# A change to a kernel

A Trainium2 kernel in raw Bass. Each change is traced through the code before it is run; then its result is given, and at the end why.

## The inputs

From the reference program:

~~~python
D_MODEL = 1024
BATCH = 1
SEQ = 1024
DEPTH = 1
GLA_HEADS = 4
GLA_DK = 64
GLA_DV = 128
GLA_KEY_W = GLA_HEADS * GLA_DK
GLA_VAL_W = GLA_HEADS * GLA_DV
GLA_GATE_RANK = 16
GLA_GATE_NORMALIZER = 16.0
GLA_CHUNK = 64
POOL_GROUPS = 4
POOL_WINDOWS = (2, 4, 8, 16)
POOL_W = D_MODEL // 2
POOL_GW = POOL_W // POOL_GROUPS
IN_WIDTHS = (GLA_KEY_W, GLA_KEY_W, GLA_VAL_W, GLA_VAL_W, GLA_GATE_RANK, POOL_W, D_MODEL, D_MODEL)
D_IN = sum(IN_WIDTHS)
N_GROUPS = 4
EXPERTS_PER_GROUP = 8
N_EXPERTS = N_GROUPS * EXPERTS_PER_GROUP
TOP_K_IN_GROUP = 2
D_EXPERT = 256
MOE_BLOCK = 128
NORM_EPS = 1e-6
MIX_WIDTH = D_MODEL
CONV_WIDTH = MIX_WIDTH // 2
ATTN_HEADS = 8
HEAD_DIM = (MIX_WIDTH - CONV_WIDTH) // ATTN_HEADS
ATTN_WIDTH = ATTN_HEADS * HEAD_DIM
CONV_K = 3
DILATED_CONFIGS = ((128, 1), (512, 4), (2048, 16))
Q_BLOCK = 128
NUM_BUCKETS = 32
MAX_DISTANCE = 1024
EPS = 1e-6
NEG = -1e30
_drawn_inputs = setup_inputs
def setup_inputs(seed=0):
    out = dict(first_inputs(seed))
    for name, value in second_inputs(seed + 1).items():
        if name != "x":
            out[name + "_2"] = value
    return out
def setup_inputs(seed=0):
    import zlib
    import numpy as np
    out = dict(_drawn_inputs(seed))
    spreads = {}
    factors = {'b_router_group': 7.763,
     'b_router_expert': 3.416,
     'conv_b_2': 8.0,
     'q_norm_w_2': 8.0,
     'k_norm_w_2': 8.0,
     'rel_bias_2': 3.091}
    for name, (base, spread) in spreads.items():
        noise = np.random.default_rng([zlib.crc32(name.encode()), seed]).standard_normal(out[name].shape)
        drawn = base * np.exp(spread * noise) if base else spread * noise
        out[name] = __import__('jax').numpy.asarray(drawn.astype(out[name].dtype))
    for name, factor in factors.items():
        out[name] = (out[name] * factor).astype(out[name].dtype)
    return out
~~~

## The kernel

This version passes the check below. Parts that the changes do not touch are left out, as marked.

~~~python
import numpy as np
import concourse.bass as bass
from concourse import mybir
F32 = mybir.dt.float32
F32R = mybir.dt.float32r
BF16 = mybir.dt.bfloat16
I32 = mybir.dt.int32
U32 = mybir.dt.uint32
ALU = mybir.AluOpType
ACTF = mybir.ActivationFunctionType
AX_X = mybir.AxisListType.X
P = 128
T = 1024
D = 1024
NT = T // P
# ... lines 16 to 24 left out
NU = 64
TERMS = ((0, 0), (0, 1), (1, 0))
def constants():
    p = np.arange(P)
    c = {}
    c["ident"] = np.eye(P, dtype=np.float32)
    same = (p[:, None] // 64) == (p[None, :] // 64)
    c["cumtri"] = (same & (p[:, None] <= p[None, :])).astype(np.float32)
    c["blk"] = (same / 64.0).astype(np.float32)
    c["upper"] = (p[:, None] < p[None, :]).astype(np.float32)
    c["ones"] = np.ones((P, P), np.float32)
    inv = np.zeros((4, 16), np.float32)
    for g in range(4):
        inv[g] = 1.0 / np.minimum(np.arange(16) + 1.0, float(2 << g))
    c["inv"] = np.broadcast_to(inv.reshape(1, 64), (P, 64))
    c["iota"] = np.broadcast_to(np.arange(P, dtype=np.float32), (P, P))
    c["base"] = np.broadcast_to(np.arange(32, dtype=np.float32) * 128.0, (P, 32))
    n = np.arange(16)
    c["tok"] = (1.0 + p[:, None] + 128.0 * (n // 2)[None, :] + 1024.0 * (n % 2)[None, :]).astype(np.float32)
    order = ["ident", "cumtri", "blk", "upper", "ones", "inv", "iota", "base", "tok"]
    at, n = {}, 0
    for k in order:
        at[k] = (n, c[k].shape[1])
        n += c[k].shape[1]
    table = np.concatenate([np.ascontiguousarray(c[k], dtype=np.float32) for k in order], axis=1)
    mask = (same & (p[:, None] <= p[None, :])).astype(np.int32)
    def bucket(rel):
        n = np.abs(rel)
        nf = np.maximum(n, 1).astype(np.float32)
        large = 8 + (np.log(nf / np.float32(8)) / np.float32(np.log(1024 / 8)) * np.float32(8)).astype(np.int32)
        return np.where(rel > 0, 16, 0) + np.where(n < 8, n, np.minimum(large, 15))
    da = np.arange(NGA) - 191
    m = np.arange(NGB) - 255
    mult = np.concatenate([(np.abs(da) <= 64).astype(int), (np.abs(m) <= 64).astype(int) + (m % 4 == 0)])
    off = np.concatenate([da, 4 * m])
    onehot = (bucket(off)[None, :] == np.arange(32)[:, None]).astype(np.float32)
    extra = np.where(mult == 0, NEG, np.log(np.maximum(mult, 1))).astype(np.float32)
    back = np.concatenate([np.arange(NGA)[::-1], NGA + np.arange(NGB)[::-1]])
    onehot, extra = onehot[:, back].copy(), extra[back]
    extra = np.broadcast_to(extra, (8, NGA + NGB)).copy()
    return at, table, mask, onehot, extra
def fa(ap, dims):
    return bass.AP(ap.tensor, ap.offset, [list(ap.ap[0])] + [list(d) for d in dims])
def flat(ap):
    return ap.rearrange("p b n -> p (b n)")
class Mute:
    def call(self, *a, **kw):
        return self
    matmul = transpose = activation = tensor_tensor = tensor_scalar = scalar_tensor_tensor = tensor_copy = call
    memset = reciprocal = copy_predicated = max = max_index = tensor_reduce = tensor_tensor_reduce = call
    dma_start = indirect_dma_start = then_inc = wait_ge = call
class Count:
    def __init__(self, nc, name, step):
        self.sem = nc.alloc_semaphore(name)
        self.step, self.n, self.value = step, 0, {}
class Tile:
    def __init__(self, k, name, pieces, slot, raw, hi, lo, after):
        tag = "_".join(str(x) for x in name)
        self.name, self.pieces, self.sem, self.after = name, pieces, f"w{slot}", after
        self.landed = (self.sem, (name, len(pieces) - 1))
        self.kk = max(p[1] for p in pieces)
        self.cc = max(p[3] for p in pieces)
        self.raw, self.hi, self.lo = raw, hi, lo
class Kernel:
    def __init__(self, nc, a, out, at):
        self.nc, self.a, self.out, self.ct = nc, a, out, at
        self.base = (nc.sbuf_base + 31) // 32 * 32
        self.count = {}
        self.dry = True
        self.ps = nc.alloc_psum_tensor("ps", [P, 8, 512], F32)
        self.banks, self.had, self.holder = {}, {}, [None] * 8
        self.nbank, self.kept = 0, set()
        self.empties = {("inc", c): ("state_made", ("state", min(4 * c + 4, 15))) for c in range(4)}
        self.empties["lg",] = ("route_vector", ("routed", NT - 1))
        self.empties["rk",] = ("rows_vector", "overflow_known")
        self.tile = {}
        constants_and_vectors(self)
        block_one(self)
        experts(self)
        block_two(self)
    def sb(self, name, shape, dt, off):
        return self.nc.alloc_sbuf_tensor_at(name, shape, dt, offset=self.base + off)
    def dram(self, name, shape, dt=F32):
        return self.nc.dram_tensor(name, shape, dt).ap()
    def cs(self, name):
        n, m = self.ct[name]
        return self.cst[:, n:n + m]
    def hit(self, name, key=None, step=1):
        if name not in self.count:
            self.count[name] = Count(self.nc, name, step)
        c = self.count[name]
        c.n += step
        if self.dry:
            c.value[key] = c.n
        assert key is None or c.value[key] == c.n, (name, key)
        return c.sem, step
    def dma(self, name, key=None):
        return self.hit(name, key, 16)
    def at(self, name, key=None):
        if self.dry:
            return None, 0
        return self.count[name].sem, self.count[name].value[key]
    def newest(self, name):
        return self.count[name].sem, self.count[name].n
    def counted(self):
        self.dry = False
        for c in self.count.values():
            c.n = 0
    def bank(self, key, n=0):
        if key not in self.banks:
            while self.nbank % 8 + n > 8 or any(self.nbank % 8 + j in self.kept for j in range(n)):
                self.nbank += 1
            self.put(key, self.nbank % 8, n)
            self.nbank += n
        return self.banks[key]
    def put(self, key, b, n):
        if key not in self.banks:
            self.banks[key] = b
            self.had[key] = list(dict.fromkeys(x for x in self.holder[b:b + n] if x is not None))
            self.holder[b:b + n] = [key] * n
        return self.banks[key]
    def emptied(self, key):
        if self.dry:
            return []
        return [self.at(*self.empties[x]) if x in self.empties else
                self.at("act_emptied" if x in self.count["act_emptied"].value else "dve_emptied", x) for x in self.had[key]]
    def add_tile(self, name, pieces, slot, raw, hi, lo, after=None):
        self.tile[name] = Tile(self, name, pieces, slot, raw, hi, lo, after)
def col_tile(w, c0, width=256):
    src = w[:, c0:c0 + width].rearrange("(k p) n -> p k n", p=P)
    return [(0, src.shape[1], 0, width, src)]
def part_bufs(k, name, raw, hi, lo):
    return ([k.sb(f"{name}_raw{i}", [P, 8, 256], F32, o) for i, o in enumerate(raw)],
            [k.sb(f"{name}_hi{i}", [P, 8, 256], F32R, o) for i, o in enumerate(hi)],
            [k.sb(f"{name}_lo{i}", [P, 8, 256], F32R, o) for i, o in enumerate(lo)])
def part_views(k, name, places):
    first = min(places)
    t = k.sb(name, [P, (max(places) - first) // 4 + 2048], F32R, first)
    return [fa(t[:, (x - first) // 4:(x - first) // 4 + 1], [(256, 8), (1, 256)]) for x in places]
def both(a, b, c):
    return bass.AP(a.tensor, a.offset + 256 * c, [list(a.ap[0]), [b.offset - a.offset, 2], [1, 256]])
def constants_and_vectors(k):
    sb = k.sb
    ncst = k.a["c_table"].shape[1]
    k.cst = sb("cst", [P, ncst], F32, 0)
    o = 4 * ncst
    k.cmask = sb("cmask", [P, P], I32, o)
    k.upb = sb("upb", [P, P], BF16, o + 512)
    k.oneb = sb("oneb", [P, P], BF16, o + 768)
# ... lines 174 to 192 left out
def block_one(k):
# ... lines 194 to 245 left out
    after = [("full", ends[19])] + [("full", ends[20])] * 3
# ... lines 247 to 254 left out
    k.rank = sb("rank", [P, NT, 2], F32, pers + 576)
# ... lines 256 to 266 left out
    k.brb = sb("brb", [P, 36], F32, pers + 1280)
# ... lines 268 to 277 left out
    k.L = rt("L", [P, NT, 32])
# ... lines 279 to 287 left out
    k.Mb = rt("Mb", [P, NT, 32], BF16)
    k.Cb = rt("Cb", [P, NT + 1, 32], BF16)
# ... lines 290 to 468 left out
def tensor_idle(k, pe, name, count, bank=None):
    key = ("idle", name)
    bk = k.bank(key, 1) if bank is None else k.put(key, bank, 1)
    k.empties[key] = ("idled", name)
    for t in k.emptied(key):
        pe.wait_ge(*t)
    for _ in range(count):
        ins = pe.matmul(k.ps[:, bk, 0:P], k.ident, k.ident, start=True, stop=True)
    ins.then_inc(*k.hit("idled", name))
# ... lines 478 to 615 left out
def tensor_gla(k, pe):
    def rows(c, i):
        key = ("r", c, i)
        if i == 0:
            pe.wait_ge(*k.at("w_lo", ("A", 15 + c)))
        k.put(key, (2 * i + c) % 3 if i < 2 else c, 1)
        for t in k.emptied(key):
            pe.wait_ge(*t)
        product_tokens(k, pe, key, ("A", 15 + c), lambda x, d: k.H1[x][:, d, i * P:(i + 1) * P]).then_inc(*k.hit("full", key))
# ... lines 625 to 631 left out
    rows(0, 0)
    tensor_scores(k, pe, 0)
    for i in range(NT):
        if i == 0 or i == NT - 2:
            rows(0, i + 1)
        if i < 2 or i == NT - 1:
            rows(1, i)
# ... lines 639 to 650 left out
def tensor_pool(k, pe, g):
    key = ("pm", g)
    bk = k.put(key, (0, 2, 4, 0)[g], 2)
    for t in k.emptied(key):
        pe.wait_ge(*t)
    pe.wait_ge(*k.at("gate_vector", ("pooled", g)))
    for half in range(2):
        ins = pe.matmul(k.ps[:, bk + half, :], k.poolw[:, g, :], k.uT[g][:, 16 + half * 512:528 + half * 512], start=True, stop=True)
    ins.then_inc(*k.hit("full", key))
def tensor_scores(k, pe, i):
    key = ("st", i)
    sb_ = k.put(key, 3, 2)
    for t in k.emptied(key):
        pe.wait_ge(*t)
    for h in range(4):
        hp, hl = h // 2, h % 2
        ins = pe.matmul(k.ps[:, sb_ + hl, hp * P:(hp + 1) * P], k.kT[hl * 64:hl * 64 + 64, hp, i * P:(i + 1) * P],
                        k.qT[hl * 64:hl * 64 + 64, hp, i * P:(i + 1) * P], start=True, stop=True)
    ins.then_inc(*k.hit("full", key))
def tensor_gla_out(k, pe, i):
    key = ("o", i)
    ob = k.put(key, 5, 2)
    for t in k.emptied(key):
        pe.wait_ge(*t)
    pe.wait_ge(*k.at("dve_emptied", ("st", i)))
    pe.wait_ge(*k.at("state_made", ("state", 2 * i + 1)))
    for h in range(4):
        hp, p0 = h // 2, (h % 2) * 64
        bk, col = ob + h % 2, (h // 2) * P
        pe.matmul(k.ps[:, bk, col:col + P], k.STm[i % 2][:, h, :], k.vt[:, i, h * P:(h + 1) * P], start=True, stop=False,
                  skip_group_check=True)
        for cc in range(2):
            c = 2 * i + cc
            if c == 0:
                continue
            ins = pe.matmul(k.ps[cc * 64:cc * 64 + 64, bk, col:col + P], k.qT[p0:p0 + 64, hp, c * 64:c * 64 + 64],
                            k.Sx[p0:p0 + 64, hp, c, :], start=False, stop=(cc == 1), skip_group_check=True)
    ins.then_inc(*k.hit("full", key))
def tensor_gla_turn(k, pe, i):
    key = ("ot", i)
    tb = k.put(key, 7, 1)
    for t in k.emptied(key):
        pe.wait_ge(*t)
    pe.wait_ge(*k.at("dve_emptied", ("o", i)))
    for h in range(4):
        ins = pe.transpose(k.ps[:, tb, h * P:(h + 1) * P], k.osc[i % 2][:, h * P:(h + 1) * P], k.ident)
    ins.then_inc(*k.hit("full", key))
def last_half(name, h):
    return (name, 7) if h else (name, 7, "first")
def tensor_branches(k, pe):
    k.nbank = 2
    for tt in range(4):
        name = ("A", 17 + tt)
        pe.wait_ge(*k.at("w_lo", name))
        for mm in range(2):
            m = 2 * tt + mm
            for t in k.bank(("bg", m), 2) * 0 or k.emptied(("bg", m)):
                pe.wait_ge(*t)
            for h in range(2):
                if m == 0:
                    pe.wait_ge(*k.at("dve_emptied", ("ot", 4 * h + 3)))
                ins = product_channels(k, pe, ("bg", m), name, mm * P, (k.ohi, k.olo), 4, parts=((512 * h, 512),))
            ins.then_inc(*k.hit("full", ("bg", m)))
            if m == 0:
                pe.wait_ge(*k.at("dve_emptied", ("pm", 3)))
            for t in k.bank(("bp", m), 2) * 0 or k.emptied(("bp", m)):
                pe.wait_ge(*t)
            if m < 7:
                product_channels(k, pe, ("bp", m), name, mm * P, (k.mhi, k.mlo), 4, k0=4).then_inc(*k.hit("full", ("bp", m)))
            else:
                for h in range(2):
                    product_channels(k, pe, ("bp", m), name, mm * P, (k.mhi, k.mlo), 4, k0=4,
                                     parts=((512 * h, 512),)).then_inc(*k.hit("full", last_half("bp", h)))
def tensor_out(k, pe):
    def out_proj(i, tt):
        key = ("op", i, tt)
        for n in ((1, 2) if tt == 2 else (tt,)):
            pe.wait_ge(*k.at("w_lo", ("O", n)))
        for t in k.bank(key, 1) * 0 or k.emptied(key):
            pe.wait_ge(*t)
        def lhs(x, c):
            if tt == 0 and x == 0 and (i == 0 or (i == 4 and c == 7)):
                pe.wait_ge(*k.at("lo_made", last_half("merged_lo", i // 4) if c == 7 else ("merged_lo", c)))
            return (k.ghi, k.glo)[x][:, c, i * P:(i + 1) * P]
        if tt == 2:
            ins = product_pair(k, pe, key, (("O", 1), ("O", 2)), lhs)
        else:
            ins = product_tokens(k, pe, key, ("O", tt), lhs)
        ins.then_inc(*k.hit("full", key))
    keep = [k.bank((x,), 1) for x in ("lg", "rk", "rows")]
    for x in ("lg", "rk", "rows"):
        for t in k.emptied((x,)):
            pe.wait_ge(*t)
    lb, rb, tb = keep
    k.kept = set(keep)
    lg = k.ps[:, lb, :].rearrange("p (i n) -> p i n", i=NT)
    def rank(i):
        pe.wait_ge(*k.at("route_vector", ("routed", i)))
        pe.matmul(k.ps[:, rb, 32 * i:32 * i + 32], k.upb[:], k.Mb[:, i, :], start=True, stop=False, skip_group_check=True)
        pe.matmul(k.ps[:, rb, 32 * i:32 * i + 32], k.oneb[:], k.Cb[:, i, :], start=False, stop=True,
                  skip_group_check=True).then_inc(*k.hit("ranked", i))
    def rows(i):
        pe.wait_ge(*k.at("rows_vector", ("row_onehot", i)))
        for j in range(2):
            ins = pe.matmul(k.ps[:, tb, 0:NE], k.rowhot[:, i % 2, j, :], k.rowval[:, i % 2, j, :],
                            start=(i == 0 and j == 0), stop=(i == NT - 1 and j == 1))
        ins.then_inc(*k.hit("rows_added", i))
    for i in range(NT):
        out_proj(i, 0)
    for i in range(NT + 1):
        if i < NT:
            out_proj(i, 2)
        if 2 <= i < NT:
            rank(i - 2)
        if i > 0:
            key = ("h2", i - 1)
            bk = k.bank(key, 2)
            for t in k.emptied(key):
                pe.wait_ge(*t)
            for c in range(KC):
                if i == NT and c == 0:
                    pe.wait_ge(*k.at("scaled", "h2_half"))
                elif c == (4 if i == NT else 0):
                    pe.wait_ge(*k.at("scaled", ("h2_scaled", i - 1)))
                ins = pe.transpose(k.ps[:, bk + c // 4, (c % 4) * P:(c % 4 + 1) * P], k.h2[(i - 1) % 2][:, c * P:(c + 1) * P], k.ident)
                if i == NT and c == 3:
                    ins.then_inc(*k.hit("full", "h2_half"))
# ... lines 778 to 785 stand in the diff
            pe.wait_ge(*k.at("router_in", 2))
            for c in range(KC):
                if i == NT and c == 0:
                    pe.wait_ge(*k.at("act_emptied", "h2_half"))
                elif c == (4 if i == NT else 0):
# ... lines 791 to 800 stand in the diff
    k.kept = set()
def tensor_turn_rows(k, pe, s, bk=0):
    v = k.xg[s][:].rearrange("p (d c) -> p c d", c=KC)
    for c in range(KC):
        ins = pe.transpose(k.ps[:, bk + c // 4, (c % 4) * P:(c % 4 + 1) * P], v[:, c, :], k.ident)
    return ins
def tensor_up(k, pe, q, s, parts):
    for c in range(KC):
        for j, (x, w) in enumerate(TERMS):
            ins = pe.matmul(k.ps[:, 2 + q, s * 256:s * 256 + 256], k.xT[q][x][:, c, :], parts[w][:, c, :],
                            start=(c == 0 and j == 0), stop=(c == KC - 1 and j == 2))
    return ins
def ya_out(e):
    return f"ya{e % 3}_out"
def tensor_turn_act(k, pe, q):
    v = k.sgm[q][:].rearrange("p (f j) -> p j f", j=2)
    for j in range(2):
        ins = pe.transpose(k.ps[:, 4, j * P:(j + 1) * P], v[:, j, :], k.ident)
    return ins
def tensor_down(k, pe, q, parts):
    wv = [x[:].rearrange("p (j h q) n -> p j h (q n)", j=2, h=2) for x in parts]
    for half in range(2):
        for f in range(2):
            for j, (x, w) in enumerate(TERMS):
                ins = pe.matmul(k.ps[:, 5 + half, :], k.aT[q][x][:, f, :], wv[w][:, f, half, :],
                                start=(f == 0 and j == 0), stop=(f == 1 and j == 2))
    return ins
def tensor_experts(k, pe):
    def turn(e):
        pe.wait_ge(*k.at(f"xg{e % 3}_in", e))
        if e > 0:
            pe.wait_ge(*k.at("xT_lo", e - 1))
        tensor_turn_rows(k, pe, e % 3).then_inc(*k.hit("xg_turned", e))
    def first_gate():
        t = k.tile["g", 0]
        pe.wait_ge(*k.at("xT_hi", 0))
        pe.wait_ge(*k.at("w_lo", t.name))
        for j, (x, w) in enumerate(TERMS):
            if j == 2:
                pe.wait_ge(*k.at("xT_lo", 0))
            for c in range(KC):
                ins = pe.matmul(k.ps[:, 2, 0:256], k.xT[0][x][:, c, :], (t.hi, t.lo)[w][:, c, :], start=(j == 0 and c == 0), stop=(j == 2 and c == KC - 1))
        return ins
    def up(e):
        q = e % 2
        if e > 0:
            pe.wait_ge(*k.at("xT_lo", e))
        if e >= 2:
            pe.wait_ge(*k.at("gated", e - 2))
        for s, kind in enumerate("gu"):
            t = k.tile[kind, e]
            pe.wait_ge(*k.at("w_lo", t.name))
            ins = first_gate() if t.name == ("g", 0) else tensor_up(k, pe, q, s, (t.hi, t.lo))
            ins.then_inc(*k.hit("e_used", t.name))
            if s == 0 and e < NE - 1:
                turn(e + 1)
    def turn_act(e):
        pe.wait_ge(*k.at("gated", e))
        if e > 0:
            pe.wait_ge(*k.at("aT_lo", e - 1))
        tensor_turn_act(k, pe, e % 2).then_inc(*k.hit("act_turned", e))
    def down(e):
        t = k.tile["d", e]
        pe.wait_ge(*k.at("aT_lo", e))
        if e > 0:
            pe.wait_ge(*k.at("ya_first", e - 1))
            pe.wait_ge(*k.at("ya_second", e - 1))
        pe.wait_ge(*k.at("w_lo", t.name))
        tensor_down(k, pe, e % 2, (t.hi, t.lo)).then_inc(*k.hit("e_used", t.name))
    pe.wait_ge(*k.at("dve_emptied", ("rows",)))
    pe.wait_ge(*k.at("rows_vector", "overflow_known"))
    tensor_idle(k, pe, "gather", 36, 7)
    turn(0)
    tensor_idle(k, pe, "rows", 5, 7)
# ... lines 875 to 993 left out
def tensor_head_scores(k, pe, u):
# ... lines 995 to 1002 left out
    for p0, s, qv in sides:
        pe.matmul(k.ps[:, s, 0:256], qv, k.kx[ch][p0:p0 + 64, blk * P:blk * P + 256], start=True, stop=True, tile_position=(p0, 0), skip_group_check=True)
    if blk == 0:
        pe.wait_ge(*k.at(*k.keys_sorted[ch]))
    for r in range(4):
        for side, (p0, s, qv) in enumerate(sides):
            ins = pe.matmul(k.ps[32 * r:32 * r + 32, s, 256:512], qv[:, 32 * r:32 * r + 32], k.kr[ch][p0:p0 + 64, r, :],
                            start=True, stop=True, tile_position=(p0, 32 * r), skip_group_check=True)
# ... lines 1011 to 1017 left out
def tensor_attention(k, pe):
    ps = k.ps
# ... lines 1020 to 1027 left out
    def out(u):
# ... lines 1029 to 1038 left out
        for c in range(2):
            vv = k.va[:, blk + c, h * 64:h * 64 + 64] if blk + c < 8 else k.va8[:, h * 64:h * 64 + 64]
            pe.matmul(o_, k.PT[sl][:, c * P:(c + 1) * P], vv, start=(c == 0), stop=False, skip_group_check=True)
        for c in range(2):
            for r in range(4):
                ins = pe.matmul(ps[32 * r:32 * r + 32, ob, h * 64:h * 64 + 64],
                                k.PT[sl][:, (2 + c) * P + 32 * r:(2 + c) * P + 32 * r + 32], k.vc[:, 2 * r + c, h * 64:h * 64 + 64],
                                start=False, stop=(c == 1), tile_position=(0, 32 * r), skip_group_check=True)
# ... lines 1047 to 1203 left out
def scalar_gla(k, act):
    def rows(c, i):
        key = ("r", c, i)
        act.wait_ge(*k.at("full", key))
        if i >= 4:
            act.wait_ge(*k.at("dve_emptied", ("o", i - 4)))
        elif i >= 2:
            act.wait_ge(*k.at("sg0_out", 14))
        dst, src = (k.rg[i % 4][:], k.ps[:, k.bank(key), :]) if 2 <= i < NT - 1 else (k.rg[i % 4][:, 256 - c * 256:512 - c * 256], k.ps[:, k.bank(key), 0:256])
        act.activation(dst, src, ACTF.Silu).then_inc(*k.hit("act_emptied", key))
    rows(0, 0)
    for i in range(NT):
        if i == 0 or i == NT - 2:
            rows(0, i + 1)
        if i < 2 or i == NT - 1:
            rows(1, i)
        if 1 <= i < NT - 2:
            rows(1, i + 1)
# ... lines 1222 to 1301 left out
def scalar_experts(k, act):
# ... lines 1303 to 1328 left out
    act.wait_ge(*k.at("route_vector", ("routed", NT - 1)))
# ... lines 1330 to 1501 left out
def rstd(k, dve, s, scale, key):
    dve.tensor_scalar(s, s, scale, EPS, ALU.mult, ALU.add).then_inc(*k.hit("vector_step"))
    dve.wait_ge(*k.newest("vector_step"))
    dve.reciprocal(s, s).then_inc(*k.hit("inverted", key))
def vector_norm1(k, dve):
# ... lines 1507 to 1534 left out
    dve.tensor_copy(k.upb[:], k.cs("upper")).then_inc(*k.hit("vector_made", ("rank_tables", 0)))
    dve.tensor_copy(k.oneb[:], k.cs("ones")).then_inc(*k.hit("vector_made", ("rank_tables", 1)))
# ... lines 1537 to 1541 left out
def vector_pool_sums(k, dve, g):
    def V(ins):
        ins.then_inc(*k.hit("vector_step"))
        dve.wait_ge(*k.newest("vector_step"))
# ... lines 1546 to 1674 left out
    m = fa(k.cmask[:], [(0, 2), (1, P)])
    for hl in range(2):
        ins = dve.copy_predicated(k.STm[i % 2][:].rearrange("p (a l) t -> p l a t", l=2)[:, hl], m,
                                  k.ps[:, sb_ + hl, 0:256].rearrange("p (h t) -> p h t", h=2))
    ins.then_inc(*k.hit("dve_emptied", ("st", i)))
def vector_gla_out(k, dve, i):
    dve.wait_ge(*k.at("squared", ("o_squared", (i, 3))))
    rstd(k, dve, k.stat[:, 16 + 4 * i:20 + 4 * i], 1.0 / P, ("o_inverse", i))
    dve.wait_ge(*k.at("rooted", ("o_root", i)))
    dve.wait_ge(*k.at("r_gained", i))
    ob = k.bank(("o", i))
    for h in range(4):
        ins = dve.scalar_tensor_tensor(k.osc[i % 2][:, h * P:(h + 1) * P], k.ps[:, ob + h % 2, (h // 2) * P:(h // 2 + 1) * P],
                                       k.stat[:, 16 + 4 * i + h:17 + 4 * i + h], k.rg[i % 4][:, h * P:(h + 1) * P], ALU.mult, ALU.mult)
    ins.then_inc(*k.hit("dve_emptied", ("o", i)))
def vector_split_o(k, dve, i):
    dve.wait_ge(*k.at("hi_made", ("o_hi", i)))
    src = k.ps[:, k.bank(("ot", i)), :].rearrange("p (h t) -> p h t", h=4)
    dve.tensor_tensor(k.olo[:, :, i * P:(i + 1) * P], src, k.ohi[:, :, i * P:(i + 1) * P], ALU.subtract).then_inc(*k.hit("dve_emptied", ("ot", i)))
def vector_branches(k, dve):
    for tt in range(4):
        rest_tile(k, dve, ("A", 18 + tt) if tt < 3 else ("O", 0))
        for mm in range(2):
            m = 2 * tt + mm
            s1, s2 = k.sg[0][m % 2], k.sg[1][m % 2]
            dve.wait_ge(*k.at("full", ("bg", m)))
            dve.wait_ge(*k.at(f"sgl0{m % 2}_in", m))
            by = k.bank(("bg", m))
            dve.tensor_tensor(s1[:], s1[:], flat(k.ps[:, by:by + 2, :]), ALU.mult).then_inc(*k.hit("dve_emptied", ("bg", m)))
            if m == 7:
                vector_last_merge(k, dve, s1, s2)
                continue
            dve.wait_ge(*k.at("full", ("bp", m)))
            dve.wait_ge(*k.at(f"sgl1{m % 2}_in", m))
            bp = k.bank(("bp", m))
            dve.tensor_tensor(s2[:], s2[:], flat(k.ps[:, bp:bp + 2, :]), ALU.mult).then_inc(*k.hit("dve_emptied", ("bp", m)))
            dve.wait_ge(*k.at("dve_emptied", ("bp", m)))
            dve.tensor_tensor(s1[:], s1[:], s2[:], ALU.add).then_inc(*k.hit("merged", ("merged", m)))
            dve.wait_ge(*k.at("hi_made", ("merged_hi", m)))
            dve.tensor_tensor(k.glo[:, m, :], s1[:], k.ghi[:, m, :], ALU.subtract).then_inc(*k.hit("lo_made", ("merged_lo", m)))
def vector_last_merge(k, dve, s1, s2):
    def low(h):
        t = slice(512 * h, 512 * h + 512)
        dve.wait_ge(*k.at("hi_made", last_half("merged_hi", h)))
        dve.tensor_tensor(k.glo[:, 7, t], s1[:, t], k.ghi[:, 7, t], ALU.subtract).then_inc(*k.hit("lo_made", last_half("merged_lo", h)))
    dve.wait_ge(*k.at("sgl11_in", 7))
    bp = k.bank(("bp", 7))
    for h in range(2):
        t = slice(512 * h, 512 * h + 512)
        dve.wait_ge(*k.at("full", last_half("bp", h)))
        dve.tensor_tensor(s2[:, t], s2[:, t], k.ps[:, bp + h, :], ALU.mult).then_inc(*k.hit("dve_emptied", last_half("bp", h)))
        dve.wait_ge(*k.at("dve_emptied", last_half("bp", h)))
        dve.tensor_tensor(s1[:, t], s1[:, t], s2[:, t], ALU.add).then_inc(*k.hit("merged", last_half("merged", h)))
        low(h)
def vector_out(k, dve):
    def take(i, tt):
        key = ("op", i, tt)
        dve.wait_ge(*k.at("full", key))
        if tt == 0:
            dve.wait_ge(*k.at(f"x{i}", "res"))
        c0, n = (256, 512) if tt == 2 else (256 * tt, 256)
        dst = k.x1[:, i, c0:c0 + n]
        dve.tensor_tensor(dst, dst, k.ps[:, k.bank(key), 0:n], ALU.add).then_inc(*k.hit("dve_emptied", key))
    for i in range(NT):
        take(i, 0)
        if i % 2 and i < 6:
            rest_tile(k, dve, ("O", 1 + i // 2))
    dve.memset(k.G8[:], -3.0e38).then_inc(*k.hit("vector_step"))
    dve.memset(k.Cb[:, 0, :], 0.0).then_inc(*k.hit("vector_step"))
    dve.wait_ge(*k.newest("vector_step"))
# ... lines 1745 to 1751 stand in the diff
        if i < NT:
            take(i, 3)
            dve.wait_ge(*k.at("squared", ("h2_squared", i)))
            if i == NT - 1:
                s = k.stat[:, 48 + i:49 + i]
                dve.wait_ge(*k.at("squared", "h2_part"))
                dve.tensor_scalar(s, s, k.stat[:, 49 + i:50 + i], EPS, ALU.add, ALU.add).then_inc(*k.hit("vector_step"))
                dve.wait_ge(*k.newest("vector_step"))
                dve.reciprocal(s, s).then_inc(*k.hit("inverted", ("h2_inverse", i)))
            else:
                rstd(k, dve, k.stat[:, 48 + i:49 + i], 1.0 / D, ("h2_inverse", i))
            dve.wait_ge(*k.at("rooted", ("h2_root", i)))
            if i == 0:
                dve.wait_ge(*k.at("router_in", 2))
            for c0, c1, key in (((0, 512, "h2_half"), (512, D, ("h2_scaled", i))) if i == NT - 1 else ((0, D, ("h2_scaled", i)),)):
                dve.scalar_tensor_tensor(k.h2[i % 2][:, c0:c1], k.x1[:, i, c0:c1], k.stat[:, 48 + i:49 + i], k.g2b[:, c0:c1], ALU.mult,
# ... lines 1768 to 1773 stand in the diff
        ins.then_inc(*k.hit("vector_step"))
        dve.wait_ge(*k.newest("vector_step"))
    L, G8, M8, X8, ohg, es = k.L, k.G8, k.M8, k.X8, k.ohg, k.es
    lg = k.ps[:, k.bank(("lg",)), :].rearrange("p (i n) -> p i n", i=NT)
    dve.wait_ge(*k.at("logits", i))
    dve.tensor_tensor(G8[:, i, 0:4], lg[:, i, 0:4], k.brb[:, 0:4], ALU.add).then_inc(*k.hit("vector_step"))
    V(dve.tensor_tensor(L[:, i, :], lg[:, i, 4:36], k.brb[:, 4:36], ALU.add))
    V(dve.max(M8[:, i, :], G8[:, i, :]))
    dve.tensor_tensor(k.gx[:, i, :], G8[:, i, 0:4], fa(M8[:, i, 0:1], [(0, 4)]), ALU.subtract).then_inc(*k.hit("vector_step"))
    V(dve.max_index(X8[:, i, :], M8[:, i, :], G8[:, i, :]))
    V(dve.tensor_tensor(ohg[:, i, :], k.cs("iota")[:, 0:4], fa(X8[:, i, 0:1], [(0, 4)]), ALU.is_equal))
    V(dve.tensor_tensor(k.eg[:], L[:, i, :].rearrange("p (g e) -> p g e", g=4), fa(ohg[:, i, :], [(1, 4), (0, 8)]), ALU.mult))
    V(dve.tensor_reduce(es[:, i, :], k.eg[:].rearrange("p g e -> p e g"), AX_X, ALU.add))
    V(dve.max(k.m8[:, i, :], es[:, i, :]))
    dve.tensor_tensor(k.w12[:, 1, i:i + 1], k.m8[:, i, 1:2], k.m8[:, i, 0:1], ALU.subtract).then_inc(*k.hit("vector_step"))
    V(dve.max_index(k.x8[:, i, :], k.m8[:, i, :], es[:, i, :]))
    V(dve.scalar_tensor_tensor(k.exp[:, i, :], fa(X8[:, i, 0:1], [(0, 2)]), 8.0, k.x8[:, i, 0:2], ALU.mult, ALU.add))
    V(dve.tensor_tensor(k.O[:, i, :, :], fa(k.cs("iota")[:, 0:1], [(0, 2), (1, 32)]), fa(k.exp[:, i, 0:1], [(1, 2), (0, 32)]), ALU.is_equal))
    dve.tensor_tensor(k.Mb[:, i, :], k.O[:, i, 0, :], k.O[:, i, 1, :], ALU.add).then_inc(*k.hit("route_vector", ("routed", i)))
    dve.wait_ge(*k.at("route_vector", ("routed", i)))
    if i >= 2:
        dve.wait_ge(*k.at("rows_added", i - 2))
    dve.tensor_tensor(k.rowval[:, i % 2, :, :], k.O[:, i, :, :], fa(k.cs("tok")[:, 2 * i:2 * i + 1], [(1, 2), (0, 32)]),
                      ALU.mult).then_inc(*k.hit("vector_step"))
    dve.tensor_tensor(k.Cb[:, i + 1, :], k.Cb[:, i, :], k.Mb[:, i, :], ALU.add).then_inc(
        *(k.hit("rows_vector", "counted") if i == NT - 1 else k.hit("route_vector", ("added", i))))
    if i < NT - 1:
        dve.wait_ge(*k.at("route_vector", ("added", i)))
def vector_rank(k, dve, i):
    def V(ins):
        ins.then_inc(*k.hit("vector_step"))
        dve.wait_ge(*k.newest("vector_step"))
    rk = k.ps[:, k.bank(("rk",)), 32 * i:32 * i + 32]
    dve.wait_ge(*k.at("ranked", i))
    V(dve.tensor_tensor(k.tr[:], k.O[:, i, :, :], fa(rk, [(0, 2), (1, 32)]), ALU.mult))
    V(dve.tensor_reduce(k.rank[:, i, :], k.tr[:], AX_X, ALU.add))
    if i >= 2:
        dve.wait_ge(*k.at("rows_added", i - 2))
    dve.tensor_scalar(k.rowhot[:, i % 2, 0, :], k.cs("iota"), k.rank[:, i, 0:1], None, ALU.is_equal).then_inc(*k.hit("vector_step"))
    dve.tensor_scalar(k.rowhot[:, i % 2, 1, :], k.cs("iota"), k.rank[:, i, 1:2], None, ALU.is_equal).then_inc(*k.hit("rows_vector", ("row_onehot", i)))
def vector_rows(k, dve):
    def put(ins):
        ins.then_inc(*k.hit("vector_step"))
        return k.newest("vector_step")
    v = k.ps[:, k.bank(("rows",)), 0:NE]
    dve.wait_ge(*k.at("rows_added", NT - 1))
    put(dve.tensor_scalar(k.rv[:], v, float(T - 1), None, ALU.add))
    put(dve.tensor_scalar(k.none_i[:], v, 0.0, float(NOROW), ALU.is_equal, ALU.mult))
    dve.wait_ge(*put(dve.tensor_scalar(k.none_f[:], v, 0.0, float(NOROW), ALU.is_equal, ALU.mult)))
    dve.wait_ge(*put(dve.tensor_scalar(k.rtok[:], k.rv[:], T - 1, None, ALU.bitwise_and)))
    dve.tensor_copy(k.row3[:, 0:3], k.rtok[:, 0:3]).then_inc(*k.hit("rows_vector", "first_rows"))
    dve.tensor_tensor(k.rowi[:, 0:NE], k.rtok[:], k.none_i[:], ALU.add).then_inc(*k.hit("rows_vector", "gather_rows"))
    dve.scalar_tensor_tensor(k.rowy[:, 0:NE], v, -1.0, k.none_f[:], ALU.add, ALU.add).then_inc(*k.hit("dve_emptied", ("rows",)))
    tot = k.ps[:, k.bank(("rk",)), 256:288]
    dve.wait_ge(*k.at("ranked", "totals"))
    dve.wait_ge(*put(dve.tensor_tensor(k.ovn[:], fa(tot[0:1, :], [(1, 32), (0, 8)]),
                                       fa(k.cst[0:1, k.ct["base"][0] + 1:k.ct["base"][0] + 9], [(0, 32), (1, 8)]), ALU.is_gt)))
    dve.wait_ge(*put(dve.tensor_reduce(k.bf[:, 0:1], flat(k.ovn[:]), AX_X, ALU.add)))
    dve.tensor_copy(k.ovi[:, 16:17], k.bf[:, 0:1]).then_inc(*k.hit("rows_vector", "count_known"))
    dve.tensor_copy(k.total[:], tot).then_inc(*k.hit("rows_vector", "overflow_known"))
def vector_overflow_rows(k, dve):
    def put(ins):
        ins.then_inc(*k.hit("o_step"))
        return k.newest("o_step")
    def V(ins):
        dve.wait_ge(*put(ins))
    sc, ct = k.sc, k.ct
    put(dve.memset(sc[0][:], 0.0))
    put(dve.memset(sc[1][:], 0.0))
    V(dve.tensor_tensor(k.ovk[:], fa(k.total[:], [(1, 32), (0, 8)]),
                        fa(k.cst[:, ct["base"][0] + 1:ct["base"][0] + 9], [(0, 32), (1, 8)]), ALU.is_gt))
    V(dve.tensor_reduce(k.obs[:], k.ovk[:], AX_X, ALU.add))
    V(dve.tensor_copy(sc[0][:, 32:64], k.obs[:]))
    cur = 0
    for s in range(5):
        V(dve.tensor_tensor(sc[1 - cur][:, 32:64], sc[cur][:, 32:64], sc[cur][:, 32 - (1 << s):64 - (1 << s)], ALU.add))
        cur = 1 - cur
    incl = sc[cur]
    V(dve.tensor_tensor(k.obs[:], incl[:, 32:64], k.obs[:], ALU.subtract))
    V(dve.tensor_scalar(k.obs[:], k.obs[:], P * 1.0, -1.0 * P, ALU.mult, ALU.add))
    rank, exp = (x[:].rearrange("p i j -> p (i j)") for x in (k.rank, k.exp))
    V(dve.tensor_tensor(k.tmp[:], fa(k.cs("iota")[:, 0:1], [(0, 16), (1, 32)]), fa(exp[:, 0:1], [(1, 16), (0, 32)]), ALU.is_equal))
    V(dve.tensor_tensor(k.tmp[:], k.tmp[:], fa(k.obs[:, 0:1], [(0, 16), (1, 32)]), ALU.mult))
    V(dve.tensor_reduce(k.ofs[:], k.tmp[:], AX_X, ALU.add))
    V(dve.tensor_tensor(k.ofs[:], k.ofs[:], rank, ALU.add))
    V(dve.tensor_scalar(k.ofs[:], k.ofs[:], -1.0 * P * NOV, None, ALU.add))
    V(dve.scalar_tensor_tensor(k.ofs[:], rank, 1.0 * P, k.ofs[:], ALU.is_ge, ALU.mult))
    V(dve.tensor_scalar(k.ofs[:], k.ofs[:], 1.0 * P * NOV, None, ALU.add))
    V(dve.tensor_copy(k.bk_i[:, 0, :], k.ofs[:]))
    V(dve.tensor_scalar(k.bk_i[:, 1, :], k.bk_i[:, 0, :], 127, None, ALU.bitwise_and))
    V(dve.tensor_scalar(k.bk_i[:, 0, :], k.bk_i[:, 0, :], 7, None, ALU.arith_shift_right))
    V(dve.tensor_copy(k.bk_f[:], k.bk_i[:]))
    for n in range(16):
        put(dve.tensor_scalar(k.inrow[:, n, :], k.cs("iota"), k.bk_f[:, 1, n:n + 1], None, ALU.is_equal))
        V(dve.tensor_scalar(k.inblk[:, n, :], k.cs("iota")[:, 0:NOV], k.bk_f[:, 0, n:n + 1], k.cs("tok")[:, n:n + 1],
                            ALU.is_equal, ALU.mult))
    i1 = incl[0:1, 32:64]
    n0 = ct["iota"][0]
    V(dve.tensor_tensor(k.be[:], fa(i1, [(0, 16), (1, 32)]), fa(k.cst[0:1, n0:n0 + 16], [(1, 16), (0, 32)]), ALU.is_le))
    V(dve.tensor_reduce(k.bf[:, 0:16], k.be[:], AX_X, ALU.add))
    V(dve.tensor_scalar(k.bf[:, 0:16], k.bf[:, 0:16], float(NE - 1), None, ALU.min))
    dve.tensor_copy(k.ovi[:, 0:16], k.bf[:, 0:16]).then_inc(*k.hit("o_tables", "slots_known"))
    v = k.ps[:, 0, 0:NOV]
    dve.wait_ge(*k.at("o_tensor", "o_rows"))
    put(dve.tensor_scalar(k.rv[:, 0:NOV], v, float(T - 1), None, ALU.add))
    put(dve.tensor_scalar(k.none_i[:, 0:NOV], v, 0.0, float(NOROW), ALU.is_equal, ALU.mult))
# ... lines 1880 to 1883 left out
def vector_experts(k, dve):
    def V(ins):
        ins.then_inc(*k.hit("vector_step"))
        dve.wait_ge(*k.newest("vector_step"))
# ... lines 1888 to 1965 left out
def vector_last_norm(k, dve):
    def V(ins):
        ins.then_inc(*k.hit("vector_step"))
        dve.wait_ge(*k.newest("vector_step"))
# ... lines 1970 to 1989 left out
        s1, s2, both = k.stat[:, 64 + 2 * i:65 + 2 * i], k.stat[:, 65 + 2 * i:66 + 2 * i], k.stat[:, 64 + 2 * i:66 + 2 * i]
# ... lines 1991 to 2014 left out
def vector_project2(k, dve):
    def V(ins):
        ins.then_inc(*k.hit("vector_step"))
        dve.wait_ge(*k.newest("vector_step"))
# ... lines 2019 to 2088 left out
def vector_attention(k, dve):
    def V(ins):
        ins.then_inc(*k.hit("vector_step"))
        dve.wait_ge(*k.newest("vector_step"))
    ps, tb = k.ps, k.tb
# ... lines 2094 to 2177 left out
def gpsimd_gather(k, pool, s, rows):
    return pool.indirect_dma_start(k.xg[s][:], None, k.h2d, bass.IndirectOffsetOnAxis(rows, 0), bounds_check=T - 1, oob_is_err=False)
# ... lines 2180 to 2182 left out
def gpsimd_experts(k, pool):
# ... lines 2184 to 2194 left out
    pool.wait_ge(*k.at("rows_vector", "first_rows"))
    for e in range(3):
        gpsimd_gather(k, pool, e, k.row3[:, e:e + 1]).then_inc(*k.dma(f"xg{e}_in", e))
    pool.wait_ge(*k.at("rows_vector", "gather_rows"))
    pool.wait_ge(*k.at("dve_emptied", ("rows",)))
    pool.wait_ge(*k.at("rows_vector", "overflow_known"))
# ... lines 2201 to 2244 left out
def sync_first(k, sp):
    a = k.a
    def rows(i):
        sp.dma_start(k.xt[i][:], a["x"][i * P:(i + 1) * P, :]).then_inc(*k.dma(f"x{i}", "in"))
    rows(0)
    rows(1)
    load_tile(k, sp, ("A", 0))
    rows(2)
    load_tile(k, sp, ("A", 1))
    for i in range(3, NT):
        rows(i)
# ... lines 2256 to 2275 left out
def sync_branches(k, sp):
# ... lines 2277 to 2309 left out
    sp.dma_start(k.brb[:], k.a["b_router"].partition_broadcast(P)).then_inc(*k.dma("router_in", 1))
# ... lines 2311 to 2487 left out
def build(nc, a, out, at):
# ... lines 2489 to 2513 left out
    for e in (pe, act, dve, pool, sp):
        e.wait_ge(*k.at("rows_vector", "overflow_known"))
# ... lines 2516 to 2537 left out
    at, table, mask, onehot, extra = constants()
# ... lines 2539 to 2559 left out
    at, arr = arrays_of({k: np.asarray(v) for k, v in inputs.items()})
# ... lines 2561 to 2564 left out
~~~

## The check

Each version is built for the chip and then run in the instruction-level simulator with its race detector on. The run must end, and the outputs must be finite and agree with the reference within bounds. A version can fail by a data race, a semaphore race, a deadlock, NaN or inf, wrong values, a read of memory that it has not written, or a refusal by the build. The simulator fills memory that was never written with NaN and refuses most reads of bytes that still belong to an earlier tile.

## Change 1, to the kernel above

~~~diff
--- before.py
+++ after.py
@@ -778,8 +778,6 @@
             ins.then_inc(*k.hit("full", key))
         if i < NT:
             out_proj(i, 3)
-        else:
-            rank(i - 2)
         if 2 <= i < NT:
             rows(i - 2)
         if i > 0:
@@ -791,10 +789,11 @@
                     pe.wait_ge(*k.at("act_emptied", ("h2", i - 1)))
                 ins = pe.matmul(lg[:, i - 1, 0:36], k.h2T[(i - 1) % 2][:, c, :], k.wr[:, c, :], start=(c == 0), stop=(c == KC - 1))
             ins.then_inc(*k.hit("logits", i - 1))
-    rows(NT - 2)
-    tensor_idle(k, pe, "route", 10)
+    rank(NT - 2)
+    tensor_idle(k, pe, "route", 14)
     rank(NT - 1)
     tensor_idle(k, pe, "rank", 5)
+    rows(NT - 2)
     rows(NT - 1)
     pe.wait_ge(*k.at("rows_vector", "counted"))
     pe.matmul(k.ps[:, rb, 256:288], k.oneb[:], k.Cb[:, NT, :], start=True, stop=True, skip_group_check=True).then_inc(*k.hit("ranked", "totals"))
@@ -1745,7 +1744,7 @@
     for i in range(NT + 1):
         if i < NT:
             take(i, 2)
-        if i >= 2:
+        if 2 <= i < NT:
             vector_rank(k, dve, i - 2)
         if i == 4:
             rest_tile(k, dve, k.worder[0])
@@ -1768,6 +1767,7 @@
                                          ALU.mult).then_inc(*k.hit("scaled", key))
         if i > 0:
             vector_route(k, dve, i - 1)
+    vector_rank(k, dve, NT - 2)
     vector_rank(k, dve, NT - 1)
 def vector_route(k, dve, i):
     def V(ins):
~~~

### Trace

1. The hunks.
- PE, iteration i = NT: `rank(i - 2)`, which is rank(6), is removed. It writes PSUM bank `rb`, columns 192:224, waits on `routed` 6 and increments `ranked`.
- PE tail: rank(6) is placed after the loop, the "route" idle goes from 10 to 14 matmuls, and rows(6) moves behind rank(7) and the "rank" idle.
- DVE loop: `if 2 <= i < NT` drops vector_rank(6) from iteration 8.
- DVE tail: vector_rank(6) now follows vector_route(7).

2. Do the counts still match their keys? PE hits `ranked` as 0..7 then totals, and `rows_added` as 0..7, both unchanged. On DVE, `rows_vector` was onehot 0..6, counted, onehot 7. It becomes onehot 0..5, counted, onehot 6, onehot 7. `hit` records values from the dry pass in code order, so "counted" takes its new value consistently. All these increments are DVE's, whose queue is strict FIFO. No mismatch.

3. Can it hang? The PE tail reaches rank(6), which needs `routed` 6 from DVE iteration 7. rank(7) needs `routed` 7; vector_route(7) needs `logits` 7, issued in PE iteration 8 before rank(6), and `rows_added` 5, issued in PE iteration 7. vector_rank(6) needs `ranked` 6 and `rows_added` 4; vector_rank(7) needs `ranked` 7 and `rows_added` 5. rows(6) and rows(7) then find their one-hots. No cycle appears.

4. Are the two-slot buffers safe? `rowhot[:,0]` for 6 is rewritten after `rows_added` 4, and `rowhot[:,1]` for 7 after `rows_added` 5. `rowval[:,1]` for 7 is written after `rows_added` 5, and `rowval[:,0]` still holds token block 6 when late rows(6) reads it. The rowval(7) write increments `vector_step`; the first `V` in vector_rank(6) waits for the newest value, so row_onehot 6 and 7 follow it. That closes the slots.

5. Which bank users did rank(6) order in iteration 8? `logits` go to bank `lb`: `pe.matmul(lg[:, i - 1, 0:36], ...)`. DVE reads that bank in vector_route. In a middle trip, i = 4, PE passes rank(2), waiting on `routed` 2, before logits(3). `routed` 2 follows route(2)'s two reads of `lg`, both completed through `V` waits. So logits(3) cannot meet route(2)'s reads.

6. At i = 8 that wait has moved behind logits(7). What still separates logits(7) from route(6)'s `lg[:, 6, ...]` reads? In DVE iteration 7 the order is h2 scaling (hits "h2_half" and `("h2_scaled", 7)`), then vector_route(6). PE transposes wait for those scaling hits, which precede route(6). The logits matmuls then wait on `act_emptied` for h2, ACT's evacuation. rows(5), in PE iteration 7, waits on row_onehot 5, which also precedes route(6). `router_in` is an input load. None of the printed waits covers route(6)'s reads. PE may therefore write bank `lb` while DVE reads it, at different columns. The Trainium skill's PSUM page says a TensorE write and a VectorE access in one bank and quadrant collide even at disjoint columns, with no hardware arbitration. The delay of transposing and evacuating is timing, not an order.

7. The same question for bank `rb`. A middle trip: rank(3) waits on `routed` 3, hit in DVE iteration 4 after vector_rank(2), whose `rk` read completed through `V`. Ordered. Before the change rank(7) was covered likewise, since vector_rank(6) preceded route(7), and rows(6) ahead of the idle also waited on row_onehot 6.

8. Now `routed` 7 precedes vector_rank(6). PE runs rank(6), hits `ranked` 6, runs 14 idle matmuls, and rank(7) finds `routed` 7 met. DVE, released by `ranked` 6, reads `rk` columns 192:224 in `dve.tensor_tensor(k.tr[:], ...)`. rank(7) writes 224:256 of the same bank on all 128 partitions. Does the idle's own wait help? Its bank skips the kept banks, and its holder is an earlier product or transpose, not vector_rank(6). The 14 matmuls only buy time. rows(6), the former wait, is now after rank(7). The pair is unordered.

9. Would values suffer otherwise? rank(7) `start=True` clears bits, not data, and rank(6) has already finished both its matmuls, so no sum is lost. The totals matmul follows rows(7), which waits on row_onehot 7, so it is after the last `rk` read.

10. The two unordered same-bank pairs are rank(7) against vector_rank(6), and logits(7) against route(6). Both have disjoint bytes and a time gap that may hide them if only actual overlap is examined, so a pass remains possible. No deadlock, stale slot or count fault competes. The forecast is a PSUM bank conflict reported as a data race, with logits(7) against route(6) met first if both are reported.

Verdict before the run: it fails with a data race (chance of passing: 30 in 100).

### Result

The version failed with a data race.

~~~text
PsumBankConflict: PSUM bank conflict (core 0): PE WRITE(ps) and the earlier DVE READ(ps) both use PSUM bank 2, partitions 0-31, and nothing orders them: the earlier instruction is DVE instruction #445 and engine PE is only synchronized with DVE instructions through #443.
Prior Instruction I-8563 : DVE TensorTensor out=[dt.float32@L_143_set+192:[[256, 128], [1, 32]]] in=[dt.float32@ps_set+1412:[[4096, 128], [1, 32]], dt.float32@brb_142_set+4:[[36, 128], [1, 32]]] op=AluOpType.add  update:S[vector_step]++1
Current Instruction I-3856 :  PE Matmult wait:S[act_emptied]>=55 out=[dt.float32@ps_set+1472:[[4096, 128], [1, 36]]] in=[dt.float32@wr_129_set:[[288, 128], [1, 36]], dt.float32@h2T1_127_set:[[1024, 128], [1, 128]]] start_tensor_calc=True stop_tensor_calc=False tile_size=(128, 128) tile_position=(0, 0) 
~~~

## Trying a fix

Step 6 found it. In bank 2, offset 1412 is `lg[:, 6, 4:36]`, route(6)'s DVE read #445; offset 1472 is logits(7), the PE write. PE is synchronized only through #443. The wait on `routed` 6 must return there. Step 8's pair needs `row_onehot` 6 before rank(7).

~~~diff
--- before.py
+++ after.py
@@ -783,4 +783,6 @@
         if i > 0:
             pe.wait_ge(*k.at("router_in", 2))
+            if i == NT:
+                pe.wait_ge(*k.at("route_vector", ("routed", NT - 2)))
             for c in range(KC):
                 if i == NT and c == 0:
@@ -792,4 +794,5 @@
     rank(NT - 2)
     tensor_idle(k, pe, "route", 14)
+    pe.wait_ge(*k.at("rows_vector", ("row_onehot", NT - 2)))
     rank(NT - 1)
     tensor_idle(k, pe, "rank", 5)
~~~

`routed` 6 follows both `lg` reads of route(6), and `row_onehot` 6 follows vector_rank(6)'s completed `rk` read, so both bank pairs are ordered. Neither wait closes a cycle: route(6) needs logits(6) and `rows_added` 4, and vector_rank(6) needs rank(6), issued earlier, and route(7), which needs logits(7) and `rows_added` 5. No count or buffer changes. The remaining risk is an order that a left-out line took from the old placement. Chance of passing: 91 in 100.

The patched version passed the check.

The run confirms that the two waits together pass; the patched version was not run on a chip. `row_onehot` 6 before rank(7) was not tested alone, so its need rests on the code. Both pairs gain a real order. The first is wider than needed: `routed` 6 comes well after route(6)'s last `lg` read, so logits(7) gives up overlap with the rest of route(6). The printed code shows no further place to mend; the lines left out were not judged.

## Why change 1 failed

The deciding rule is on the Trainium skill's PSUM page: a TensorE write and a VectorE read in one bank and quadrant collide even at disjoint columns, and the hardware does not arbitrate. Before the change, `rank(i - 2)` at i = NT carried the wait on `routed` 6 ahead of logits(7), and vector_rank(6) stood before route(7) and its `routed` 7.

On a chip an overlap of the two raises `PSUM_COLLISION` (status 1004) and can return wrong data; this version was not run there.

The trace in hindsight. Step 6 decided it: it named logits(7) against route(6)'s `lg` reads and found no remaining wait, exactly the reported pair. Step 10's guess that this pair is met first fits the run, and its doubt that a time gap might hide the pair is settled: the checker objects to missing order.

The pair of step 8, rank(7) against vector_rank(6) in bank `rb`, was not reported: the message names one conflict only, so that this pair is also unordered rests on the code. The patched version orders it with the wait on `row_onehot` 6 before rank(7), and keeps the late places of rank(6), rows(6) and vector_rank(6).

To carry over. When a PE instruction is moved later or out of an iteration, list the waits it carried and check which later accesses to a PSUM bank and quadrant shared with another engine relied on them. When the other engine's read is moved behind an increment, check which waits on that increment had covered the read. Disjoint columns or idle matmuls do not replace the order.
